# A change to a kernel

A Trainium2 kernel in raw Bass. Each change is traced through the code before it is run; then its result is given, and at the end why.

## The inputs

From the reference program:

~~~python
D_MODEL = 1024
BATCH = 1
SEQ = 1024
DEPTH = 2
DEC_BATCH = 1
DEC_SEQ = 64
PAST_LEN = 2048
CHUNK = 64
N_EVEN = (DEPTH + 1) // 2
N_ODD = DEPTH // 2
EPS = 1e-6
A_HEADS = 16
A_KV_HEADS = 4
A_HEAD_DIM = 64
A_GROUP = A_HEADS // A_KV_HEADS
A_WIDTH = A_HEADS * A_HEAD_DIM
WINDOW = 128
WIN_CHUNKS = -(-WINDOW // CHUNK)
WIN_ROWS = WIN_CHUNKS * CHUNK
B_HEADS = 4
B_DK = 128
B_DV = 256
B_WIDTH = B_HEADS * B_DV
B_LOWRANK = 16
B_GATE_NORM = 16.0
C_WIDTH = 1536
C_BLOCKS = 8
C_BLOCK = C_WIDTH // C_BLOCKS
CONV_W = 4
LRU_C = 8.0
MIX_EVEN = A_WIDTH + B_WIDTH
SPLIT_EVEN = (A_WIDTH, A_KV_HEADS * A_HEAD_DIM, A_KV_HEADS * A_HEAD_DIM,
              B_HEADS * B_DK, B_HEADS * B_DK, B_WIDTH, B_LOWRANK, MIX_EVEN)
IN_EVEN = sum(SPLIT_EVEN)
IN_ODD = 2 * C_WIDTH
kernel_name = "hybrid_swa_gla_rglru_stream_step"
~~~

The reference program's inputs, by name, type and shape:

~~~text
x_prompt: float32 [1, 1024, 1024]
x_sample: float32 [1, 64, 1024]
cache_swa_k: float32 [1, 1, 128, 4, 64]
cache_swa_v: float32 [1, 1, 128, 4, 64]
state_gla: float32 [1, 1, 4, 128, 256]
cache_conv: float32 [1, 1, 3, 1536]
state_lru: float32 [1, 1, 1536]
norm_even: float32 [1, 1024]
w_in_even: float32 [1, 1024, 5648]
w_gate_lr: float32 [1, 16, 512]
b_gate_lr: float32 [1, 512]
sinks: float32 [1, 16]
gla_norm: float32 [1, 256]
w_out_even: float32 [1, 2048, 1024]
norm_odd: float32 [1, 1024]
w_in_odd: float32 [1, 1024, 3072]
conv_w: float32 [1, 4, 1536]
conv_b: float32 [1, 1536]
w_rg_a: float32 [1, 8, 192, 192]
b_rg_a: float32 [1, 1536]
w_rg_i: float32 [1, 8, 192, 192]
b_rg_i: float32 [1, 1536]
lru_lambda: float32 [1, 1536]
w_out_odd: float32 [1, 1536, 1024]
norm_final: float32 [1024]
~~~

## The kernel

This version passes the check below. Parts that the changes do not touch are left out, as marked.

~~~python
from contextlib import ExitStack
import numpy as np
import concourse.bass as bass
from concourse import mybir
F32 = mybir.dt.float32
F32R = mybir.dt.float32r
ALU = mybir.AluOpType
ACT = mybir.ActivationFunctionType
AX = mybir.AxisListType
P = 128
DM = 1024
SEQ, DEC = 1024, 64
LIVE = SEQ + DEC
NCH = 3
CW = 364
TOK = NCH * CW
KD = DM // P
EPS = 1e-6
CHUNK = 64
A_HEADS, A_KV, A_DIM = 16, 4, 64
WIN = 128
B_HEADS, B_DK, B_DV, B_LOW = 4, 128, 256, 16
GATE_NORM = 16.0
CWID, CBLK, CONV_W = 1536, 192, 4
KC = CWID // P
EXT = CONV_W - 1
# ... lines 27 to 44 stand in the diff
VC_BLR = 24
VC_GN = 28
VC_SINK = 30
VC_C = 46
VB = 12
VC_ALL = VC_C + KC * VB
CC_ID, CC_ONE, CC_CAUSAL, CC_DIST = 0, 128, 256, 384
CC_SLOPE = CC_DIST + 2 * P
CC_ALL = CC_SLOPE + A_HEADS
NT = 9
ATT_UNITS = 2 * NT
ARENA = 14400
def one(t, k):
    return t[bass.ds(k, 1)].rearrange("a p n -> p (a n)")
def slot(t, k, a=0, b=None):
    return t[:, bass.ds(k, 1), a:t.shape[2] if b is None else b].rearrange("p a n -> p (a n)")
# ... lines 61 to 68 left out
def build_program(nc, xT, weights, vecs_d, consts_d, wlr_d, kc_d, vc_d, sg_d,
# ... lines 70 to 73 left out
    with ctx:
# ... lines 75 to 81 left out
        def sem(name):
            return ctx.enter_context(nc.semaphore(name))
        H = sb("H", [P, MIX, TOK], F32R)
        y_at = at_byte[0]
        Y = sb("Y", [P, MIX, TOK])
        Yr = sb("Yr", [P, MIX, TOK], F32R, at=y_at)
        raw = sb("raw", [P, 2, PIECE])
        w_hi = sb("w_hi", [P, 2, PIECE], F32R)
        w_lo = sb("w_lo", [P, 2, PIECE], F32R)
# ... lines 91 to 93 left out
        rT = sb("rT", [P, NT])
# ... lines 95 to 120 left out
        rb = part(ARENA - TOK, TOK)
# ... lines 122 to 129 left out
        PT = part(8072, 2, 512)
# ... lines 131 to 133 left out
        kT = Y[:, 14:16, :]
        E = part(0, TOK)
        Ei = part(TOK, TOK)
        qg = part(2 * TOK, TOK)
        kg = part(3 * TOK, TOK)
        kd = part(4 * TOK, TOK)
# ... lines 140 to 148 left out
        elast = part(o0 + 1792, LIVE // CHUNK)
# ... lines 150 to 155 left out
        ps = ctx.enter_context(nc.psum_tensor("ps", [P, 8, 512], F32))
        sets = [ps[:, 0:3, :], ps[:, 3:6, :]]
        def chunks(ap):
            return ap.rearrange("p (c n) -> p c n", c=NCH)
        def setv(s):
            return sets[s][:, :, 0:CW]
        ident = consts[:, CC_ID:CC_ID + P]
        ones = consts[:, CC_ONE:CC_ONE + P]
        causal = consts[:, CC_CAUSAL:CC_CAUSAL + P]
        dist = consts[:, CC_DIST:CC_DIST + 2 * P]
        w_in = [sem("w_in0"), sem("w_in1")]
        x_in = [sem(f"x_in{b}") for b in range(KD)]
        vecs_in, consts_in, wlr_in, vcache_in = sem("vecs_in"), sem("consts_in"), sem("wlr_in"), sem("vcache_in")
        k_all_in, kz_in, gstate_in = sem("k_all_in"), sem("kz_in"), sem("gstate_in")
# ... lines 170 to 176 stand in the diff
        bc_done, rb_done, rt_init, xn_done = sem("bc_done"), sem("rb_done"), sem("rt_init"), sem("xn_done")
        h_hi_done, h_lo_done = sem("h_hi_done"), sem("h_lo_done")
        v_done, v_free = sem("v_done"), sem("v_free")
        a_zeroed, vz_ready, gate_tanh = sem("a_zeroed"), sem("vz_ready"), sem("gate_tanh")
        gated, blr_ready, es_done = sem("gated"), sem("blr_ready"), sem("es_done")
        sink_neg, sink_cur = sem("sink_neg"), sem("sink_cur")
        s_done, s_free, mx_done, nm_done, ds_done = sem("s_done"), sem("s_free"), sem("mx_done"), sem("nm_done"), sem("ds_done")
        exp_done, den_done, rcp_done, p_done = sem("exp_done"), sem("den_done"), sem("rcp_done"), sem("p_done")
# ... lines 185 to 191 stand in the diff
        gds_done, s_upd, go_done, go_saved = sem("gds_done"), sem("s_upd"), sem("go_done"), sem("go_saved")
        sq2_done, gn_done, gn_std, gn_rstd, gs_done, bn_done, b_done = (sem(n) for n in (
            "sq2_done", "gn_done", "gn_std", "gn_rstd", "gs_done", "bn_done", "b_done"))
        y_hi_done, y_lo_done = sem("y_hi_done"), sem("y_lo_done")
        lam_act, nsp_ready, cur_ready, xc_zeroed = (sem(n) for n in (
# ... lines 197 to 204 stand in the diff
            for s in range(2):
# ... lines 206 to 226 stand in the diff
            with pool.Fori(1, PIECES // 2) as i:
                for s in range(2):
# ... lines 229 to 237 stand in the diff
                    for m, (lw, rx) in enumerate(((w_hi, rhs_hi), (w_lo, rhs_hi), (w_hi, rhs_lo))):
                        for c in range(NCH):
# ... lines 240 to 245 stand in the diff
            def in_block(s, st, piece, before):
                pe.wait_ge(drained[st], before)
                project(s, K8, piece, H_hi, H_lo, st).then_inc(piece_done, 1)
            def sum_squares(n):
                pe.wait_ge(acc_done, KD * (n + 1))
                for t in range(NT):
                    m = TOK - SEQ if t == NT - 1 else P
                    mm = pe.matmul(ps[0:m, 7, t:t + 1], acc[:, t * P:t * P + m], ones[:, 0:1], start=True, stop=True)
                mm.then_inc(ssq_done, 1)
            def broadcast(n, bank):
                pe.wait_ge(diag_done, n + 1)
                for t in range(NT):
                    m = TOK - SEQ if t == NT - 1 else P
                    dst = ps[:, bank, CW:CW + m] if t == NT - 1 else ps[:, 6 + t // 4, (t % 4) * P:(t % 4 + 1) * P]
# ... lines 260 to 278 stand in the diff
                mm = project(0, [k], PC_LR, H_hi, H_lo, 0, first=(k == 0), last=(k == KD - 1), at0=k, ready=(h_lo_done, 0))
                if k == KD - 1:
                    mm.then_inc(piece_done, 1)
            for k in range(3):
                low_rank_input(k)
            for k in K8:
                if k + 3 < KD:
                    low_rank_input(k + 3)
                b = project(1, [k], PC_K, H_hi, H_lo, 1, first=(k == 0), last=(k == KD - 1), at0=k)
            b.then_inc(piece_done, 1)
            pe.wait_ge(drained[0], 1)
            for k in K8:
                if k == 2:
                    sum_squares(0)
# ... lines 293 to 303 stand in the diff
            def scores(u, U):
                t, b = unit(u)
# ... lines 306 to 310 left out
                pe.matmul(ps[0:r, 3 + u % 2, :].rearrange("p (j n) -> p j n", j=2)[:, :, c0:c0 + k1 - k0],
# ... lines 312 to 316 left out
            def transposes(u, U):
# ... lines 318 to 320 left out
                for kt, _, rows in key_tiles(t):
                    for j in range(2):
                        mm = pe.transpose(ps[0:rows, 5 + u % 2, (2 * kt + j) * P:(2 * kt + j + 1) * P],
                                          Ssb[:, u % 3, j, kt * P:kt * P + rows], ident)
                mm.then_inc(pt_done, 1)
            def mix_values(u, U):
# ... lines 327 to 330 left out
                tiles = key_tiles(t)
                for n, (kt, tile, rows) in enumerate(tiles):
                    for j in range(2):
                        mm = pe.matmul(ps[:, 7, 0:r], Vz[0:rows, tile, 64 * (1 - j):64 * (1 - j) + P],
# ... lines 335 to 345 stand in the diff
                    if 0 <= s - 2 < ATT_UNITS:
# ... lines 347 to 368 stand in the diff
                for c in range(NCH):
                    mm = pe.matmul(sets[0][:, c, 0:CW], wlr_cur[:, :], blrT[:, c * CW:(c + 1) * CW],
# ... lines 371 to 389 stand in the diff
                    r = tile_rows(t)
                    if t >= 2:
                        pe.wait_ge(at_masked, T0 + t - 1)
                        pe.wait_ge(kdz_done, T0 + t - 1)
                    cols = slice(t * P, t * P + r)
                    pe.matmul(ps[0:r, t % 2, 0:r], kg[:, cols], qg[:, cols], start=True, stop=True).then_inc(at_done, 1)
                    pe.transpose(ps[0:r, 2 + 3 * (t % 2), 0:P], kd[:, cols], ident).then_inc(kdt_done, 1)
                def back(t):
# ... lines 398 to 412 left out
                    for e in range(2):
                        cols = slice(e * P, (e + 1) * P)
                        pe.matmul(ps[:, 3 + t % 2, e * P:e * P + r], Vb[0:r, t, cols], aT[0:r, t % 2, 0:r],
                                  start=True, stop=False)
                        for h in range(r // CHUNK):
# ... lines 418 to 421 left out
                            mm = pe.matmul(ps[:, 3 + t % 2, e * P + h * CHUNK:e * P + (h + 1) * CHUNK], state,
                                           qg[:, n * CHUNK:(n + 1) * CHUNK], start=False, stop=(h == r // CHUNK - 1))
                    mm.then_inc(go_done, 1)
# ... lines 425 to 427 left out
                        front(t + 1)
                    back(t)
# ... lines 430 to 444 stand in the diff
                        piece = base + 4 * i + 2 * half
                        if not half:
                            pe.wait_ge(drained[0], use[0] + i)
                        if first:
                            for k in range(3):
                                out_tile(0, kt, half, k, piece, ready)
                            for k in range(kt):
                                if k + 3 < kt:
                                    out_tile(0, kt, half, k + 3, piece, ready)
                                if k == 0 and not half:
                                    pe.wait_ge(drained[1], use[1])
                                out_tile(1, kt, half, k, piece + 1, ready)
                        else:
# ... lines 458 to 471 stand in the diff
            out_projection(8, PC_OE, USE_OE, 0)
            U_hi, U_lo = ur[:, 0, :, :], ur[:, 1, :, :]
            def odd_group(i, p, first=False):
                piece = PC_C + 2 * C_PCS * i + C_PCS * p
                u = [USE_C[st] + 12 * i + 6 * p for st in range(2)]
                G = 6 * i + 3 * p
                for n in range(3):
                    if first and n < 2:
# ... lines 480 to 493 stand in the diff
                        v = c_use(m, n)
# ... lines 495 to 504 stand in the diff
            odd_group(0, 1)
            with pe.Fori(1, 2) as i:
                for p in range(2):
                    odd_group(i, p)
            out_projection(6, PC_OO, USE_OO, MIX)
# ... lines 510 to 512 left out
        def _(act):
# ... lines 514 to 518 left out
            act.sem_inc(pt_free, 2)
# ... lines 520 to 572 left out
            def attend(g, more):
                U = ATT_UNITS * g
                for s in range(ATT_UNITS + 3):
                    if s < ATT_UNITS:
                        t, r3 = unit(s)[0], s % 3
                        r = tile_rows(t)
                        c0, c1 = key_cols(t)
                        act.wait_ge(ds_done, U + s + 1)
                        for j in range(2):
                            act.activation(Ssb[0:r, r3, j, c0:c1], Ssb[0:r, r3, j, c0:c1], ACT.Exp,
                                           bias=sm[0:r, r3, 2 + j:3 + j], scale=float(A_DIM) ** -0.5,
                                           accum_out=sm[0:r, r3, 6 + j:7 + j])
                        act.activation(sm[0:r, r3, 8:10], sm[0:r, r3, 4:6], ACT.Exp).then_inc(exp_done, 1)
                    if more and s in (5, 10):
                        gate_tanh_of(0, USE_A1[0] + 4 * g + s // 5)
                    if more and s == ATT_UNITS - 1:
                        load_keys(g + 1)
                    if 2 <= s < ATT_UNITS + 2:
                        u = s - 2
                        t, _ = unit(u)
                        r = tile_rows(t)
                        act.wait_ge(pt_done, U + u + 4)
                        act.wait_ge(o_done, U + u + 1)
                        if t == NT - 1:
                            for kt, rows in ((0, P), (1, DEC)):
                                last = act.activation(
                                    PT[0:rows, u % 2, 2 * kt * P:2 * (kt + 1) * P].rearrange(
                                        "p (j n) -> p j n", j=2)[:, :, 0:r],
                                    ps[0:rows, 5 + u % 2, 2 * kt * P:2 * (kt + 1) * P].rearrange(
                                        "p (j n) -> p j n", j=2)[:, :, 0:r], ACT.Copy)
                        else:
                            c = 2 * P if t == 0 else 0
                            last = act.activation(PT[:, u % 2, c:512], ps[:, 5 + u % 2, c:512], ACT.Copy)
                        last.then_inc(pt_free, 1)
# ... lines 607 to 611 left out
            def low_rank_in(h):
                act.dma_start(wlr_cur[:, :], one(wlr_d, h)).then_inc(wlr_in, 16)
                act.activation(cur_b[:, 0:1], vecs[:, bass.ds(VC_BLR + h, 1)], ACT.Copy).then_inc(bias_ready, 1)
            def log_gate(h):
                act.wait_ge(lora_done, h + 1)
                act.activation(chunks(E), setv(0), ACT.Abs, bias=cur_b[:, 0:1]).then_inc(z_act, 1)
                act.wait_ge(z_act, 3 * h + 1)
                act.activation(E, E, ACT.Exp, scale=-1.0).then_inc(z_act, 1)
                act.wait_ge(z_act, 3 * h + 2)
                act.activation(E, E, ACT.Ln, bias=1.0).then_inc(z_act, 1)
            def decays(h):
                act.wait_ge(gc_done, h + 1)
                act.activation(Ei, E, ACT.Exp, scale=-1.0 / GATE_NORM).then_inc(e_done, 1)
                act.wait_ge(e_done, 2 * h + 1)
                act.activation(E, E, ACT.Exp, scale=1.0 / GATE_NORM).then_inc(e_done, 1)
            act.wait_ge(vecs_in, 16)
            act.dma_start(wlr_cur[:, :], wlr_d[0]).then_inc(wlr_in, 16)
            act.activation(cur_b[:, 0:1], vecs[:, VC_BLR:VC_BLR + 1], ACT.Copy).then_inc(bias_ready, 1)
            act.wait_ge(bias_ready, 1)
            act.wait_ge(vz_ready, A_KV)
            act.wait_ge(o_free, A_KV * ATT_UNITS + 1)
            act.wait_ge(kdz_zeroed, 1)
            log_gate(0)
            decays(0)
# ... lines 636 to 656 stand in the diff
                    act.wait_ge(kdt_done, T0 + t + 1)
                    if t >= 2:
                        act.wait_ge(go_done, T0 + t - 1)
                    for h in range(tile_rows(t) // CHUNK):
                        rows = slice(h * CHUNK, (h + 1) * CHUNK)
                        mm = act.activation(kdz[rows, t % 2, h, :], ps[rows, 2 + 3 * (t % 2), 0:P], ACT.Copy)
                    mm.then_inc(kdz_done, 1)
                act.wait_ge(s_upd, 17 * i + 16)
                act.dma_start(one(gla_p_out, i), St[:, 16 % 3, :]).then_inc(gla_saved, 16)
                act.wait_ge(s_upd, 17 * i + 17)
                act.wait_ge(go_saved, T0 + NT)
# ... lines 668 to 677 stand in the diff
                    gate_tanh_b(1)
                    root()
                    act.wait_ge(b_done, i + 1)
                    return
                act.wait_ge(piece_done, PC_OE)
                for k in range(MIX):
# ... lines 684 to 687 left out
                    if k == MIX - 2:
                        act.wait_ge(b_done, B_HEADS)
                    act.activation(H[:, k, :], Y[:, k, :], ACT.Copy).then_inc(y_hi_done, 1)
# ... lines 691 to 723 left out
            with act.Fori(0, 2) as i:
                for p in range(2):
                    piece = PC_C + 2 * C_PCS * i + C_PCS * p
                    u = [USE_C[st] + 12 * i + 6 * p for st in range(2)]
                    G = 6 * i + 3 * p
                    act.wait_ge(cur_ready, 2 * i + p + 1)
                    for n in range(3):
                        act.wait_ge(cv_done, G + n + 1)
# ... lines 732 to 738 stand in the diff
                        if m:
                            act.wait_ge(c_scan, 2 * G + 2 * m)
                        act.activation(chunks(ti), setv(vi % 2), ACT.Tanh, bias=cur_n[:, m, 3:4], scale=0.5)\
                           .then_inc(drained[vi % 2], 1)
                        act.wait_ge(drained[vr % 2], u[vr % 2] + vr // 2 + 1)
                        act.activation(aa, tr, ACT.Exp, bias=cur_n[:, m, 0:1], scale=cur_n[:, m, 0:1]).then_inc(c_a, 1)
                        if m:
                            act.wait_ge(c_y, G + m)
                        act.activation(th, tr, ACT.Tanh, bias=cur_n[:, m, 1:2], scale=cur_n[:, m, 1:2])
                        act.wait_ge(c_a, 2 * G + 2 * m + 1)
                        act.activation(sa, aa, ACT.Square).then_inc(c_a, 1)
                        act.wait_ge(c_w, G + m + 1)
                        act.activation(th, th, ACT.Sqrt).then_inc(c_sqrt, 1)
# ... lines 752 to 764 stand in the diff
            for b in range(KD):
                act.wait_ge(xn_done, b + 1)
# ... lines 767 to 769 left out
            act.wait_ge(gla_saved, 32 * B_HEADS)
            act.wait_ge(k_saved, 32)
            act.wait_ge(v_saved, 32)
        @block.vector
        def _(dve):
            dve.sem_inc(s_free, 2)
            dve.sem_inc(o_free, 1)
            dve.memset(acc, 0.0).then_inc(acc_zero, 1)
            dve.memset(rT[:, :], 1.0).then_inc(rt_init, 1)
# ... lines 779 to 782 left out
            def norm_factors(n):
                dve.wait_ge(ssq_done, n + 1)
                parts = [(slice(0, P), slice(0, NT - 1)), (slice(0, TOK - SEQ), slice(NT - 1, NT))]
                for r, c in parts:
                    mm = dve.tensor_scalar(rT[r, c], ps[r, 7, c], 1.0 / DM, EPS, ALU.mult, ALU.add)
                mm.then_inc(ms_done, 1)
                dve.wait_ge(std_done, n + 1)
                for r, c in parts:
                    mm = dve.reciprocal(rT[r, c], rT[r, c])
# ... lines 792 to 829 left out
            def q_in(b, st, piece):
                dve.wait_ge(piece_done, piece + 1)
                dve.tensor_tensor(chunks(q[:, b, :]), setv(st), chunks(rb), ALU.mult).then_inc(drained[st], 1)
            def attend(g, more):
# ... lines 834 to 841 left out
                for s in range(ATT_UNITS + 4):
                    if s >= 4:
                        u = s - 4
                        t, b = unit(u)
                        r = tile_rows(t)
# ... lines 847 to 852 stand in the diff
                            gate_in(0, piece, 2 * g + (s // 5 + 1))
                        else:
                            q_in(s // 5 - 3, 0, piece)
                    if s < ATT_UNITS:
# ... lines 857 to 861 left out
                        for j in range(2):
                            last = dve.scalar_tensor_tensor(
                                Ssb[0:r, r3, j, c0:c1], dist[0:r, c0:c1], cur_sink[0:r, 2, 2 * b + j:2 * b + j + 1],
                                ps[0:r, 3 + s % 2, j * 256 + c0:j * 256 + c1], ALU.mult, ALU.add)
                        last.then_inc(s_free, 1)
# ... lines 867 to 905 left out
            dve.wait_ge(k_saved, 32)
            dve.wait_ge(vz_ready, A_KV)
            dve.memset(Y[:, KD:MIX, LIVE:TOK], 0.0).then_inc(y_zeroed, 1)
            dve.wait_ge(y_zeroed, 1)
            dve.memset(kdz, 0.0).then_inc(kdz_zeroed, 1)
            def log_gate(h, use):
                dve.wait_ge(z_act, 3 * h + 1)
                dve.tensor_scalar(chunks(Ei), setv(0), cur_b[:, 0:1], 0.0, ALU.add, ALU.min).then_inc(drained[0], 1)
                dve.wait_ge(z_act, 3 * h + 3)
                dve.wait_ge(drained[0], use)
                dve.tensor_tensor(Ei, Ei, E, ALU.subtract).then_inc(z_sub, 1)
                dve.wait_ge(z_sub, h + 1)
                for c in range(0, TOK, CHUNK):
# ... lines 919 to 952 stand in the diff
                    r = tile_rows(t)
                    dve.wait_ge(at_done, T0 + t + 1)
                    if t >= 2:
                        dve.wait_ge(go_done, T0 + t - 1)
                    dve.tensor_tensor(aT[0:r, t % 2, 0:r], ps[0:r, t % 2, 0:r], causal[0:r, 0:r], ALU.mult)\
# ... lines 958 to 965 left out
                for t in range(NT):
# ... lines 967 to 970 left out
                    for h in range(tile_rows(t) // CHUNK):
# ... lines 972 to 979 left out
                        state = Sst if t == NT - 1 else St[:, n % 3, :]
                        dve.scalar_tensor_tensor(St[:, (n + 1) % 3, :], state, elast[:, n:n + 1],
# ... lines 982 to 988 stand in the diff
                    dve.wait_ge(b_gate, 2 * i + n + 1)
                    dve.scalar_tensor_tensor(gs[:, n, :], tb[:, n, :], 1.0, gs[:, n, :], ALU.add, ALU.mult)\
                       .then_inc(gs_done, 1)
                def mean_square():
                    dve.wait_ge(gn_done, i + 1)
                    dve.tensor_scalar(chunks(kd), setv(1), 1.0 / B_DV, EPS, ALU.mult, ALU.add)\
                       .then_inc(drained[1], 1)
                def root_inverse():
                    dve.wait_ge(gn_std, i + 1)
                    dve.reciprocal(kd, kd).then_inc(gn_rstd, 1)
                def scale():
# ... lines 1000 to 1013 left out
                if not last:
                    mean_square()
# ... lines 1016 to 1021 stand in the diff
                    if k == 2:
                        mean_square()
# ... lines 1024 to 1026 left out
                    if k == 10:
                        scale()
# ... lines 1029 to 1153 left out
def kernel(**inputs):
# ... lines 1155 to 1157 left out
    w_in, w_oe = f["w_in_even"][0], f["w_out_even"][0]
# ... lines 1159 to 1161 left out
    def columns(piece, w, cols):
        kt = w.shape[0] // P
        W[piece, :, :kt * P] = w[:, cols].reshape(kt, P, P).transpose(1, 0, 2).reshape(P, kt * P)
    def values(piece, w, c):
        v = w[:, c:c + 256].reshape(2, 4, P, 256).transpose(0, 2, 1, 3).reshape(2, P, PIECE)
        W[piece:piece + 2] = v
    def block_of(c):
        return np.arange(c, c + P)
    values(PC_V, w_in, OFF_V)
    columns(PC_LR, w_in, block_of(OFF_LR))
    for b in range(2):
        columns(PC_K + b, w_in, block_of(OFF_K + b * P))
    for g in range(A_KV):
        for b in range(2):
            columns(PC_A + A_PCS * g + b, w_in, block_of(OFF_G + (2 * g + b) * P))
# ... lines 1177 to 1187 stand in the diff
            columns(PC_OE + at, w_oe[half * 8 * P:(half + 1) * 8 * P], block_of(m * P))
            columns(PC_OO + at, w_oo[half * 6 * P:(half + 1) * 6 * P], block_of(m * P))
    for g in range(4):
        a = PC_C + C_PCS * g
        for n in range(3):
            columns(a + n, w_ino, block_of((3 * g + n) * P))
            columns(a + 4 + 2 * n, w_ino, block_of(CWID + (3 * g + n) * P))
        for n, name in enumerate(("w_rg_a", "w_rg_i")):
            both = np.zeros((3 * P, 3 * P), dt)
            for b in range(2):
                sl = slice(b * CBLK, (b + 1) * CBLK)
# ... lines 1199 to 1205 stand in the diff
    xT[:, :, SEQ:LIVE] = f["x_sample"][0].T.reshape(KD, P, DEC)
    vecs = np.zeros((P, VC_ALL), dt)
    for n, name in enumerate(("norm_even", "norm_odd", "norm_final")):
# ... lines 1209 to 1257 left out
~~~

## The check

Each version is built for the chip and then run in the instruction-level simulator with its race detector on. The run must end, and the outputs must be finite and agree with the reference within bounds. A version can fail by a data race, a semaphore race, a deadlock, NaN or inf, wrong values, a read of memory that it has not written, or a refusal by the build. The simulator fills memory that was never written with NaN and refuses most reads of bytes that still belong to an earlier tile. The race detector takes semaphore waits and drains, with what follows from them, as order. Queue order serves between TensorE's matmuls and transposes, except in the row-tile case below; on another engine it does not order a compute instruction's write after an earlier compute instruction's read, whatever the distance. It also counts as data races, when nothing orders them, two engines on one PSUM bank and 32-partition quadrant, reads included; two matmuls from different row tiles of one tiling mode into one bank and quadrant; and two Pool instructions in which different Q7 cores both read or both write the same 16 partitions, the cores being counted from each operand's start partition. A wait on an engine's compute instruction covers its earlier compute instructions. Most reads of SBUF or PSUM bytes last written under another tensor's name are refused, padding included.

## Change 1, to the kernel above

~~~diff
--- before.py
+++ after.py
@@ -27,18 +27,20 @@
 MIX = 16
 OFF_Q, OFF_K, OFF_V, OFF_BQ, OFF_BK, OFF_BV, OFF_LR, OFF_G = 0, 1024, 1280, 1536, 2048, 2560, 3584, 3600
 PIECE = 1024
-PC_LR, PC_K, PC_V = 0, 1, 4
-PC_A, A_PCS = 6, 4
-PC_B, B_PCS = PC_A + A_KV * A_PCS, 6
-PC_OE = PC_B + B_HEADS * B_PCS
+PC_LR, PC_K, PC_V = 0, 1, 3
+PC_A, A_PCS = 5, 4
+PC_B0 = PC_A + A_KV * A_PCS
+PC_B, B_PCS = PC_B0 + 2, 6
+PC_OE = PC_B + B_HEADS * B_PCS - 2
 PC_C, C_PCS = PC_OE + 2 * KD, 9
 PC_OO = PC_C + 4 * C_PCS
-PIECES = PC_OO + 2 * KD
+PIECES = PC_OO + 2 * KD + 1
+HALF = PIECE // 2
 USE_A = (2, 1)
 USE_A1 = (USE_A[0] + 2, USE_A[1] + 2)
-USE_B = (USE_A1[0] + 4 * (A_KV - 1), USE_A1[1])
-USE_B1 = (USE_B[0] + 1, USE_B[1])
-USE_OE = (USE_B1[0] + 3 * B_HEADS, USE_B1[1] + 3 * B_HEADS)
+USE_B0 = USE_A1[0] + 4 * (A_KV - 1)
+USE_B = (USE_B0 + 3, USE_A1[1])
+USE_OE = (USE_B[0] + 3 * B_HEADS - 2, USE_B[1] + 3 * B_HEADS - 1)
 USE_C = (USE_OE[0] + 4, USE_OE[1] + 4)
 USE_OO = (USE_C[0] + 24, USE_C[1] + 24)
 VC_N = (0, 8, 16)
@@ -170,7 +172,8 @@
         res_in = [sem("res_in0"), sem("res_in1")]
         x1_saved, k_saved, v_saved, gla_saved = sem("x1_saved"), sem("k_saved"), sem("v_saved"), sem("gla_saved")
         small_saved, y_saved = sem("small_saved"), sem("y_saved")
-        w_hi_done, w_split, piece_done = sem("w_hi_done"), sem("w_split"), sem("piece_done")
+        w_hi_done, w_split = sem("w_hi_done"), sem("w_split")
+        half_done, piece_done = sem("half_done"), sem("piece_done")
         drained = [sem("drained0"), sem("drained1")]
         acc_zero, sq_done, acc_done, ssq_done = sem("acc_zero"), sem("sq_done"), sem("acc_done"), sem("ssq_done")
         ms_done, std_done, rt_done, diag_done = sem("ms_done"), sem("std_done"), sem("rt_done"), sem("diag_done")
@@ -185,7 +188,7 @@
         pt_done, pt_free, o_done, o_free = sem("pt_done"), sem("pt_free"), sem("o_done"), sem("o_free")
         bias_ready, lora_done, z_act, z_neg, z_sub, gc_done = (sem(n) for n in (
             "bias_ready", "lora_done", "z_act", "z_neg", "z_sub", "gc_done"))
-        e_done, kd_done, s0_ready, b_gate = sem("e_done"), sem("kd_done"), sem("s0_ready"), sem("b_gate")
+        q_ready, k0_ready, e_done, kd_done, s0_ready, b_gate = sem("q_ready"), sem("k0_ready"), sem("e_done"), sem("kd_done"), sem("s0_ready"), sem("b_gate")
         el_done, kt_done, y_zeroed = sem("el_done"), sem("kt_done"), sem("y_zeroed")
         at_done, kdt_done, at_masked, kdz_done, kdz_zeroed = (sem(n) for n in (
             "at_done", "kdt_done", "at_masked", "kdz_done", "kdz_zeroed"))
@@ -197,8 +200,8 @@
             "lam_act", "nsp_ready", "cur_ready", "xc_zeroed"))
         cv_step, cv_done, u_hi_done, u_lo_done, cvo_done = (sem(n) for n in (
             "cv_step", "cv_done", "u_hi_done", "u_lo_done", "cvo_done"))
-        c_tanh, c_gates, c_a, c_w, c_sqrt, c_iu, c_b, c_scan, c_gy, c_y, lro_done = (sem(n) for n in (
-            "c_tanh", "c_gates", "c_a", "c_w", "c_sqrt", "c_iu", "c_b", "c_scan", "c_gy", "c_y", "lro_done"))
+        c_tanh, c_a, c_w, c_sqrt, c_iu, c_b, c_scan, c_gy, c_y, lro_done = (sem(n) for n in (
+            "c_tanh", "c_a", "c_w", "c_sqrt", "c_iu", "c_b", "c_scan", "c_gy", "c_y", "lro_done"))
         block = ctx.enter_context(nc.Block())
         @block.sync
         def _(sp):
@@ -206,21 +209,23 @@
                 sp.dma_start(raw[:, s, :], weights[s]).then_inc(w_in[s], 16)
             with sp.Fori(1, PIECES // 2) as i:
                 for s in range(2):
-                    sp.wait_ge(w_split, 2 * i + (s - 1))
+                    sp.wait_ge(w_split, 4 * i + 2 * (s - 1))
                     sp.dma_start(raw[:, s, :], one(weights, 2 * i + s)).then_inc(w_in[s], 16)
         @block.gpsimd
         def _(pool):
             def split(i, s, first):
                 pool.wait_ge(w_in[s], 16 * i + 16)
-                if not first:
-                    pool.wait_ge(piece_done, 2 * i + (s - 1))
-                pool.tensor_tensor(w_hi[:, s, :].rearrange("p (k n) -> p k n", n=P),
-                                   raw[:, s, :].rearrange("p (k n) -> p k n", n=P), every_tile_ones,
-                                   ALU.mult).then_inc(w_hi_done, 1)
-                pool.wait_ge(w_hi_done, 2 * i + (s + 1))
-                pool.tensor_tensor(w_lo[:, s, :], raw[:, s, :], w_hi[:, s, :].bitcast(F32),
-                                   ALU.subtract).then_inc(w_split, 1)
-            every_tile_ones = ones.rearrange("p (k n) -> p k n", k=1).to_broadcast([P, PIECE // P, P])
+                for h in range(2):
+                    cols = slice(h * HALF, (h + 1) * HALF)
+                    if not first:
+                        pool.wait_ge((half_done, piece_done)[h], 2 * i + (s - 1))
+                    pool.tensor_tensor(w_hi[:, s, cols].rearrange("p (k n) -> p k n", n=P),
+                                       raw[:, s, cols].rearrange("p (k n) -> p k n", n=P), every_tile_ones,
+                                       ALU.mult).then_inc(w_hi_done, 1)
+                    pool.wait_ge(w_hi_done, 4 * i + (2 * s + h + 1))
+                    pool.tensor_tensor(w_lo[:, s, cols], raw[:, s, cols], w_hi[:, s, cols].bitcast(F32),
+                                       ALU.subtract).then_inc(w_split, 1)
+            every_tile_ones = ones.rearrange("p (k n) -> p k n", k=1).to_broadcast([P, HALF // P, P])
             pool.wait_ge(consts_in, 16)
             for s in range(2):
                 split(0, s, True)
@@ -229,9 +234,10 @@
                     split(i, s, False)
         @block.tensor
         def _(pe):
-            def project(s, kts, piece, rhs_hi, rhs_lo, st, first=True, last=True, at0=0, ready=None):
-                pe.wait_ge(w_split, piece + 1)
+            def project(s, kts, piece, rhs_hi, rhs_lo, st, first=True, last=True, at0=0, ready=None, half_end=3):
                 for n, k in enumerate(kts):
+                    if (at0 + n) % 4 == 0:
+                        pe.wait_ge(w_split, 2 * piece + ((at0 + n) // 4 + 1))
                     if ready is not None:
                         pe.wait_ge(ready[0], ready[1] + k + 1)
                     w = slice((at0 + n) * P, (at0 + n + 1) * P)
@@ -240,6 +246,8 @@
                             mm = pe.matmul(sets[st][:, c, 0:CW], lw[:, s, w], rx[:, k, c * CW:(c + 1) * CW],
                                            start=(first and n == 0 and m == 0),
                                            stop=(last and n == len(kts) - 1 and m == 2))
+                    if at0 + n == half_end:
+                        mm.then_inc(half_done, 1)
                 return mm
             H_hi, H_lo = H[:, 0:KD, :], H[:, KD:2 * KD, :]
             K8 = range(KD)
@@ -260,19 +268,22 @@
                     mm = pe.matmul(dst, ones, diag[:, t, 0:m], start=True, stop=True)
                 mm.then_inc(bc_done, 1)
             def project_v(piece, base):
-                pe.wait_ge(w_split, piece + 2)
                 for t in range(NT):
                     m = TOK - SEQ if t == NT - 1 else P
                     if t >= 2:
                         pe.wait_ge(v_free, base + t - 1)
                     for k in K8:
+                        if t == 0 and k % 2 == 0:
+                            pe.wait_ge(w_split, 2 * piece + (k // 2 + 1))
                         wk = slice((k % 4) * 256, (k % 4) * 256 + 256)
+                        s = 1 - k // 4
                         for n, (lx, rw) in enumerate(((H_hi, w_hi), (H_hi, w_lo), (H_lo, w_hi))):
-                            mm = pe.matmul(ps[0:m, 6 + t % 2, 0:256], lx[:, k, t * P:t * P + m], rw[:, k // 4, wk],
+                            mm = pe.matmul(ps[0:m, 6 + t % 2, 0:256], lx[:, k, t * P:t * P + m], rw[:, s, wk],
                                            start=(k == 0 and n == 0), stop=(k == KD - 1 and n == 2))
+                        if t == NT - 1 and k % 2:
+                            mm.then_inc((half_done, piece_done)[k // 2 % 2], 1)
                     if t < NT - 1:
                         mm.then_inc(v_done, 1)
-                mm.then_inc(piece_done, 2)
             pe.sem_inc(pt_done, 3)
             pe.sem_inc(o_done, 2)
             def low_rank_input(k):
@@ -293,11 +304,11 @@
                 if k == 6:
                     broadcast(0, 5)
                 a = project(0, [k], PC_K + 1, H_hi, H_lo, 0, first=(k == 0), last=(k == KD - 1), at0=k)
-            a.then_inc(piece_done, 2)
+            a.then_inc(piece_done, 1)
             pe.wait_ge(rb_done, 1)
             project_v(PC_V, 0)
             for n in range(A_PCS):
-                in_block(n % 2, n % 2, PC_A + n, USE_A[n % 2] + n // 2)
+                in_block(1 - n % 2, n % 2, PC_A + n, USE_A[n % 2] + n // 2)
             pe.wait_ge(v_free, NT)
             pe.wait_ge(drained[1], USE_A1[1])
             pe.wait_ge(a_zeroed, 3)
@@ -335,11 +346,12 @@
                                        PT[0:rows, u % 2, (2 * kt + j) * P:(2 * kt + j) * P + r],
                                        start=(n == 0 and j == 0), stop=(n == len(tiles) - 1 and j == 1))
                 mm.then_inc(o_done, 1)
-            def attend(g, more):
+            def attend(g, blocks, steps):
                 pe.wait_ge(drained[0], USE_A1[0] + 4 * g)
                 pe.wait_ge(kz_in, 32 * g + 32)
                 pe.wait_ge(vz_ready, g + 1)
                 U = ATT_UNITS * g
+                tiles = -(-3 * KD // steps)
                 for s in range(ATT_UNITS + 3):
                     if s < ATT_UNITS:
                         scores(s, U + s)
@@ -347,22 +359,26 @@
                         transposes(s - 2, U + (s - 2))
                     if s >= 3:
                         mix_values(s - 3, U + (s - 3))
-                    if more and s < 20:
-                        n, f = s // 5, s % 5
+                    if s < blocks * steps:
+                        n, f = s // steps, s % steps
+                        piece = PC_A + A_PCS * (g + 1) + n
                         if f == 0:
                             pe.wait_ge(drained[0], USE_A1[0] + 4 * g + n)
-                            pe.wait_ge(w_split, PC_A + A_PCS * (g + 1) + n + 1)
-                        for x in range(5 * f, min(5 * f + 5, 3 * KD)):
+                        for x in range(tiles * f, min(tiles * (f + 1), 3 * KD)):
                             k, m = x // 3, x % 3
+                            if k % 4 == 0 and m == 0:
+                                pe.wait_ge(w_split, 2 * piece + (k // 4 + 1))
                             lw, rx = ((w_hi, H_hi), (w_lo, H_hi), (w_hi, H_lo))[m]
                             for c in range(NCH):
-                                mm = pe.matmul(sets[0][:, c, 0:CW], lw[:, n % 2, k * P:(k + 1) * P],
+                                mm = pe.matmul(sets[0][:, c, 0:CW], lw[:, 1 - n % 2, k * P:(k + 1) * P],
                                                rx[:, k, c * CW:(c + 1) * CW], start=(x == 0), stop=(x == 3 * KD - 1))
-                        if f == 4:
+                            if (k, m) == (3, 2):
+                                mm.then_inc(half_done, 1)
+                        if f == steps - 1:
                             mm.then_inc(piece_done, 1)
             with pe.Fori(0, A_KV - 1) as g:
-                attend(g, True)
-            attend(A_KV - 1, False)
+                attend(g, A_PCS, 5)
+            attend(A_KV - 1, 2, 9)
             def low_rank(h, before):
                 pe.wait_ge(wlr_in, 16 * h + 16)
                 pe.wait_ge(drained[0], before)
@@ -371,19 +387,18 @@
                                    start=True, stop=True)
                 mm.then_inc(lora_done, 1)
             pe.wait_ge(blr_ready, 1)
-            low_rank(0, USE_B[0])
+            low_rank(0, USE_B0 + 2)
             pe.wait_ge(pt_free, A_KV * ATT_UNITS + 2)
             pe.wait_ge(o_free, A_KV * ATT_UNITS + 1)
-            with pe.Fori(0, B_HEADS) as i:
-                u0, u1 = USE_B1[0] + 3 * i, USE_B1[1] + 3 * i
+            def gla_head(i, last):
+                u0, u1 = USE_B[0] + 3 * i, USE_B[1] + 3 * i
                 piece = PC_B + B_PCS * i
-                in_block(0, 0, piece, u0)
-                in_block(1, 1, piece + 1, u1)
-                low_rank(i + 1, u0 + 1)
-                project_v(piece + 2, NT * (i + 1))
-                pe.wait_ge(kd_done, i + 1)
-                pe.wait_ge(drained[0], u0 + 2)
-                pe.wait_ge(drained[1], u1 + 1)
+                if not last:
+                    low_rank(i + 1, u0)
+                project_v(piece, NT * (i + 1))
+                pe.wait_ge(q_ready, i + 1)
+                if not last:
+                    pe.wait_ge(drained[0], u0 + 1)
                 pe.wait_ge(v_free, NT * (i + 2))
                 T0 = NT * i
                 def front(t):
@@ -430,15 +445,22 @@
                 pe.wait_ge(go_saved, T0 + NT)
                 pe.wait_ge(at_masked, T0 + NT)
                 pe.wait_ge(kdz_done, T0 + NT)
-                in_block(0, 1, piece + 4, u1 + 1)
-                in_block(1, 0, piece + 5, u0 + 2)
-                pe.wait_ge(drained[1], u1 + 2)
+                u0 = u0 if last else u0 + 1
+                in_block(1, 1, piece + 2, u1)
+                in_block(0, 0, piece + 3, u0)
+                pe.wait_ge(drained[1], u1 + 1)
                 pe.wait_ge(sq2_done, i + 1)
                 for c in range(NCH):
                     for e in range(2):
                         mm = pe.matmul(sets[1][:, c, 0:CW], ones, sq2[:, e, c * CW:(c + 1) * CW],
                                        start=(e == 0), stop=(e == 1))
                 mm.then_inc(gn_done, 1)
+                if not last:
+                    in_block(1, 0, piece + 4, u0 + 1)
+                    in_block(0, 1, piece + 5, u1 + 2)
+            with pe.Fori(0, B_HEADS - 1) as i:
+                gla_head(i, False)
+            gla_head(B_HEADS - 1, True)
             def out_projection(kt, base, use, ready):
                 def pair(i, first):
                     for half in range(2):
@@ -458,14 +480,14 @@
                             for s in range(2):
                                 if s and not half:
                                     pe.wait_ge(drained[1], use[1] + i)
-                                project(s, range(half * kt, (half + 1) * kt), piece + s, H, Yr, s,
+                                project(1 - s, range(half * kt, (half + 1) * kt), piece + s, H, Yr, s,
                                         first=not half, last=half == 1).then_inc(piece_done, 1)
                 pair(0, True)
                 with pe.Fori(1, KD // 2) as i:
                     pair(i, False)
             def out_tile(s, kt, half, k, piece, ready):
                 row = half * kt + k
-                mm = project(s, [row], piece, H, Yr, s, first=(row == 0), last=(row == 2 * kt - 1), at0=k,
+                mm = project(1 - s, [row], piece, H, Yr, s, first=(row == 0), last=(row == 2 * kt - 1), at0=k,
                              ready=(y_lo_done, ready))
                 if k == kt - 1:
                     mm.then_inc(piece_done, 1)
@@ -480,14 +502,14 @@
                         for k in K8:
                             if (n, k) == (1, 4):
                                 broadcast(1, 2)
-                            mm = project(n, [k], piece + n, H_hi, H_lo, n, first=(k == 0), last=(k == KD - 1),
+                            mm = project(1 - n, [k], piece + n, H_hi, H_lo, n, first=(k == 0), last=(k == KD - 1),
                                          at0=k, ready=(h_lo_done, KD))
                         mm.then_inc(piece_done, 1)
                         if n == 0:
                             sum_squares(1)
                         continue
                     pe.wait_ge(drained[n % 2], u[n % 2] + n // 2)
-                    project((p + n) % 2, K8, piece + n, H_hi, H_lo, n % 2).then_inc(piece_done, 1)
+                    project((p + n + 1) % 2, K8, piece + n, H_hi, H_lo, n % 2).then_inc(piece_done, 1)
                 for m in range(3):
                     kts = ((0, 1), (0, 1, 2), (1, 2))[m]
                     for n in range(2):
@@ -495,10 +517,10 @@
                         pe.wait_ge(drained[v % 2], u[v % 2] + v // 2)
                         if n == 0 and m < 2:
                             pe.wait_ge(u_lo_done, G + 2 + m)
-                        project((p + 3 + 2 * m) % 2, kts, piece + 3 + 2 * m, U_hi, U_lo, v % 2,
-                                at0=n * len(kts)).then_inc(piece_done if n else c_gates, 1)
+                        project((p + 2 * m) % 2, kts, piece + 3 + 2 * m, U_hi, U_lo, v % 2, at0=4 * n,
+                                half_end=None).then_inc(piece_done if n else half_done, 1)
                     v = c_use(m, 2)
-                    in_block((p + 4 + 2 * m) % 2, v % 2, piece + 4 + 2 * m, u[v % 2] + v // 2)
+                    in_block((p + 1 + 2 * m) % 2, v % 2, piece + 4 + 2 * m, u[v % 2] + v // 2)
             pe.wait_ge(drained[0], USE_C[0])
             pe.wait_ge(drained[1], USE_C[1] - 1)
             odd_group(0, 0, first=True)
@@ -636,21 +658,21 @@
             def head(i, last):
                 piece = PC_B + B_PCS * i
                 act.dma_start(Sst, one(sg_d, i)).then_inc(gstate_in, 16)
-                low_rank_in(i + 1)
-                act.wait_ge(bias_ready, i + 2)
-                act.wait_ge(kd_done, i + 1)
-                act.wait_ge(drained[1], USE_B1[1] + 3 * i + 1)
-                act.wait_ge(el_done, i + 1)
-                log_gate(i + 1)
+                if not last:
+                    low_rank_in(i + 1)
+                    act.wait_ge(bias_ready, i + 2)
                 for t in range(NT):
+                    if not last and t == 5:
+                        act.wait_ge(q_ready, i + 1)
+                        log_gate(i + 1)
                     r = tile_rows(t)
                     if t < NT - 1:
                         act.wait_ge(v_done, (NT - 1) * (i + 1) + t + 1)
                     else:
-                        act.wait_ge(piece_done, piece + 4)
+                        act.wait_ge(piece_done, piece + 2)
                     act.activation(Vb[0:r, t, :], ps[0:r, 6 + t % 2, 0:256], ACT.Copy,
-                               scale=rT[0:r, t:t + 1]).then_inc(v_free, 1)
-                    if t == 4:
+                                   scale=rT[0:r, t:t + 1]).then_inc(v_free, 1)
+                    if not last and t == 5 + 2:
                         decays(i + 1)
                 T0 = NT * i
                 for t in range(NT):
@@ -668,10 +690,11 @@
                 act.dma_start(one(gla_s_out, i), St[:, 17 % 3, :]).then_inc(gla_saved, 16)
                 act.activation(sq2, Y[:, bass.ds(2 * i + 8, 2), :], ACT.Square).then_inc(sq2_done, 1)
                 def gate_tanh_b(n):
-                    act.wait_ge(drained[1 - n], (USE_B1[1] + 3 * i + 2, USE_B1[0] + 3 * i + 3)[n])
+                    use = (USE_B[1] + 3 * i + 1, USE_B[0] + 3 * i + (1 if last else 2))[n]
+                    act.wait_ge(drained[1 - n], use)
                     act.activation(tb[:, n, :], gs[:, n, :], ACT.Tanh, scale=0.5).then_inc(b_gate, 1)
                 def root():
-                    act.wait_ge(drained[1], USE_B1[1] + 3 * i + 3)
+                    act.wait_ge(drained[1], USE_B[1] + 3 * i + 2)
                     act.activation(kd, kd, ACT.Sqrt).then_inc(gn_std, 1)
                 gate_tanh_b(0)
                 if not last:
@@ -732,7 +755,7 @@
                         act.activation(ur[:, 0, n, :], U[:, n, :], ACT.Copy).then_inc(u_hi_done, 1)
                     for m in range(3):
                         vr, vi, vg = (c_use(m, n) for n in range(3))
-                        act.wait_ge(c_gates, G + m + 1)
+                        act.wait_ge(half_done, piece + 4 + 2 * m)
                         act.activation(chunks(tr), setv(vr % 2), ACT.Tanh, bias=cur_n[:, m, 2:3], scale=0.5)\
                            .then_inc(drained[vr % 2], 1)
                         act.wait_ge(piece_done, piece + 4 + 2 * m)
@@ -752,13 +775,13 @@
                         act.wait_ge(c_b, G + m + 1)
                         act.wait_ge(drained[vg % 2], u[vg % 2] + vg // 2 + 1)
                         act.activation(gc, cgz, ACT.Tanh, scale=0.5).then_inc(c_tanh, 1)
-                    act.wait_ge(c_y, G + 3)
-            act.wait_ge(lro_done, 12)
+            act.wait_ge(piece_done, PC_OO)
+            with act.Fori(0, KC - 1) as k:
+                act.activation(slot(H, k), slot(Y, k), ACT.Copy).then_inc(y_hi_done, 1)
+            act.wait_ge(c_y, KC)
+            act.activation(H[:, KC - 1, :], Y[:, KC - 1, :], ACT.Copy).then_inc(y_hi_done, 1)
             act.dma_start(conv_out, cvo[:, :, :]).then_inc(small_saved, 16)
             act.dma_start(lru_out, lro[:, :, :]).then_inc(small_saved, 16)
-            act.wait_ge(piece_done, PC_OO)
-            with act.Fori(0, KC) as k:
-                act.activation(slot(H, k), slot(Y, k), ACT.Copy).then_inc(y_hi_done, 1)
             out_residual(x1_d, USE_OO, 2 * KD, False)
             norm_roots(2)
             norm_copy(2, 2)
@@ -847,6 +870,13 @@
                         dve.wait_ge(o_done, U + u + 3)
                         y = slot(Y, 2 * g + b, t * P, t * P + r)
                         dve.tensor_tensor(y, ps[:, 7, 0:r], y, ALU.mult).then_inc(o_free, 1)
+                    if not more and s in (9, 18):
+                        n = s // 9 - 1
+                        if n == 0:
+                            dve.wait_ge(k_saved, 32)
+                        dve.wait_ge(piece_done, PC_B0 + n + 1)
+                        dve.tensor_tensor(chunks(kT[:, n, :]), setv(0), chunks(rb), ALU.mult)\
+                           .then_inc(drained[0], 1)
                     if more and s and s % 5 == 0:
                         piece = PC_A + A_PCS * (g + 1) + (s // 5 - 1)
                         if s < 15:
@@ -919,34 +949,34 @@
                     e = min(c + CHUNK, TOK)
                     last = dve.tensor_tensor_scan(E[:, c:e], ones[:, 0:e - c], Ei[:, c:e], 0.0, ALU.mult, ALU.add)
                 last.then_inc(gc_done, 1)
-            log_gate(0, USE_B[0] + 1)
+            def decays(h):
+                dve.wait_ge(e_done, 2 * h + 2)
+                dve.tensor_copy(elast, E[:, 0:LIVE].rearrange("p (c n) -> p c n", n=CHUNK)[:, :, CHUNK - 1])\
+                   .then_inc(el_done, 1)
+            def k_to_ends(h):
+                dve.tensor_tensor(kd[:, 0:LIVE].rearrange("p (c n) -> p c n", n=CHUNK),
+                                  kg[:, 0:LIVE].rearrange("p (c n) -> p c n", n=CHUNK),
+                                  elast.rearrange("p (c n) -> p c n", n=1).to_broadcast([P, LIVE // CHUNK, CHUNK]),
+                                  ALU.mult).then_inc(kd_done, 1)
+            log_gate(0, USE_B0 + 3)
+            decays(0)
+            dve.tensor_tensor(kg, kT[:, 0, :], Ei, ALU.mult).then_inc(k0_ready, 1)
+            dve.wait_ge(k0_ready, 1)
+            dve.wait_ge(el_done, 1)
+            k_to_ends(0)
+            dve.wait_ge(kd_done, 1)
+            dve.scalar_tensor_tensor(qg, kT[:, 1, :], float(B_DK) ** -0.5, E, ALU.mult, ALU.mult).then_inc(q_ready, 1)
             def split_mix(k):
                 dve.wait_ge(y_hi_done, k + 1)
                 dve.tensor_tensor(Yr[:, k, :], Y[:, k, :], H[:, k, :].bitcast(F32), ALU.subtract)\
                    .then_inc(y_lo_done, 1)
             def head(i, last):
-                u0, u1 = USE_B1[0] + 3 * i, USE_B1[1] + 3 * i
+                u0, u1 = USE_B[0] + 3 * i, USE_B[1] + 3 * i
                 piece = PC_B + B_PCS * i
                 dve.memset(St[:, 0, :], 0.0).then_inc(s0_ready, 1)
-                dve.wait_ge(e_done, 2 * i + 2)
-                dve.tensor_copy(elast, E[:, 0:LIVE].rearrange("p (c n) -> p c n", n=CHUNK)[:, :, CHUNK - 1])\
-                   .then_inc(el_done, 1)
-                dve.wait_ge(el_done, i + 1)
-                dve.tensor_tensor(Ei, Ei, rb, ALU.mult).then_inc(es_done, 1)
-                dve.tensor_tensor(E, E, rb, ALU.mult).then_inc(es_done, 1)
-                dve.wait_ge(es_done, 2 * i + 2)
-                dve.wait_ge(piece_done, piece + 1)
-                dve.tensor_tensor(chunks(kg), setv(0), chunks(Ei), ALU.mult).then_inc(drained[0], 1)
-                dve.wait_ge(drained[0], u0 + 1)
-                dve.tensor_tensor(kd[:, 0:LIVE].rearrange("p (c n) -> p c n", n=CHUNK),
-                                  kg[:, 0:LIVE].rearrange("p (c n) -> p c n", n=CHUNK),
-                                  elast.rearrange("p (c n) -> p c n", n=1).to_broadcast([P, LIVE // CHUNK, CHUNK]),
-                                  ALU.mult).then_inc(kd_done, 1)
-                dve.wait_ge(piece_done, piece + 2)
-                dve.scalar_tensor_tensor(chunks(qg), setv(1), float(B_DK) ** -0.5, chunks(E), ALU.mult, ALU.mult)\
-                   .then_inc(drained[1], 1)
-                dve.wait_ge(drained[1], u1 + 1)
-                log_gate(i + 1, u0 + 2)
+                if not last:
+                    dve.wait_ge(q_ready, i + 1)
+                    log_gate(i + 1, u0 + 1)
                 T0 = NT * i
                 dve.wait_ge(s0_ready, i + 1)
                 def mask(t):
@@ -982,7 +1012,7 @@
                                                  ps[:, 6 + h, 0:256], ALU.mult, ALU.add).then_inc(s_upd, 1)
                 save(NT - 1)
                 def gate_in(n):
-                    dve.wait_ge(piece_done, piece + 5 + n)
+                    dve.wait_ge(piece_done, piece + 3 + n)
                     dve.tensor_tensor(chunks(gs[:, n, :]), setv(1 - n), chunks(rb), ALU.mult)\
                        .then_inc(drained[1 - n], 1)
                 def gate(n):
@@ -1016,6 +1046,21 @@
                     gate(1)
                     root_inverse()
                     scale()
+                    decays(i + 1)
+                    dve.wait_ge(el_done, i + 2)
+                    dve.tensor_tensor(Ei, Ei, rb, ALU.mult).then_inc(es_done, 1)
+                    dve.tensor_tensor(E, E, rb, ALU.mult).then_inc(es_done, 1)
+                    dve.wait_ge(es_done, 2 * i + 2)
+                    dve.wait_ge(piece_done, piece + 5)
+                    dve.tensor_tensor(chunks(kg), setv(0), chunks(Ei), ALU.mult).then_inc(drained[0], 1)
+                    dve.wait_ge(drained[0], u0 + 3)
+                    k_to_ends(i + 1)
+                    dve.wait_ge(kd_done, i + 2)
+                    dve.wait_ge(piece_done, piece + 6)
+                    dve.scalar_tensor_tensor(chunks(qg), setv(1), float(B_DK) ** -0.5, chunks(E), ALU.mult, ALU.mult)\
+                       .then_inc(drained[1], 1)
+                    dve.wait_ge(drained[1], u1 + 3)
+                    dve.sem_inc(q_ready, 1)
                     dve.wait_ge(gla_saved, 32 * i + 32)
                     return
                 for k in range(MIX):
@@ -1177,11 +1222,12 @@
             columns(PC_A + A_PCS * g + 2 + b, w_in, block_of(OFF_Q + (2 * g + b) * P))
     for h in range(B_HEADS):
         a = PC_B + B_PCS * h
-        columns(a, w_in, block_of(OFF_BK + h * P))
-        columns(a + 1, w_in, block_of(OFF_BQ + h * P))
-        values(a + 2, w_in, OFF_BV + h * B_DV)
+        kq = a - 2 if h else PC_B0
+        columns(kq, w_in, block_of(OFF_BK + h * P))
+        columns(kq + 1, w_in, block_of(OFF_BQ + h * P))
+        values(a, w_in, OFF_BV + h * B_DV)
         for b in range(2):
-            columns(a + 4 + b, w_in, block_of(OFF_G + (8 + 2 * h + b) * P))
+            columns(a + 2 + b, w_in, block_of(OFF_G + (8 + 2 * h + b) * P))
     for m in range(KD):
         for half in range(2):
             at = 4 * (m // 2) + 2 * half + m % 2
@@ -1199,7 +1245,7 @@
                 both[sl, sl] = f[name][0, 2 * g + b]
             for m, kts in enumerate(((0, 1), (0, 1, 2), (1, 2))):
                 for x, kt in enumerate(kts):
-                    at = n * len(kts) + x
+                    at = 4 * n + x
                     W[a + 3 + 2 * m, :, at * P:(at + 1) * P] = both[kt * P:(kt + 1) * P, m * P:(m + 1) * P]
     xT = np.zeros((KD, P, TOK), dt)
     xT[:, :, :SEQ] = f["x_prompt"][0].T.reshape(KD, P, SEQ)
~~~

### Trace

1. Hunks in order.
 - Constants: no pad piece after PC_K; PC_B0 holds head 0's k and q; PIECES gets a tail piece; USE_* are recomputed.
 - Semaphores: half_done, q_ready and k0_ready are added, c_gates goes.
 - SP and Pool: the weight split works by half pieces.
 - PE: half waits and increments, slot parity, project_v, attend with blocks/steps, gla_head (next k and q at the head's end).
 - Act: log_gate moved to t == 5, the odd group waits on half_done, the c_y and lro_done waits go, the final H copies start earlier.
 - DVE: kT reused for k and q, E/kg/kd/qg built earlier.
 - Host: columns reordered.

2. Piece numbers. PC_V=3, PC_A=5, PC_B0=21, PC_B=23, PC_OE=23+24-2=45, PC_C=61, PC_OO=97, PIECES=114 (even). Head i uses 23+6i: v at +0,+1, gates at +2,+3, next k,q at +4,+5. The last head ends at 44, so piece_done reaches 45. Host: head 1's k is a-2=27=23+4. These agree.

3. Slot parity. Piece 3 is in slot 1, and project_v takes `s = 1 - k // 4`. PC_A=5 takes slot `1 - n % 2`. 45 and 97 are odd, with `1 - s`. Odd group p=0: 61 gives (0+0+1)%2=1; gates 64 give slot 0; 65 gives 1. p=1: 70 gives 0, 73 gives 1. All match.

4. Split counts. Piece 2i+s gives w_hi_done 4i+2s+h+1 and w_split 2·piece+h+1. SP for i=1,s=0 waits w_split 2, which is piece 0 split whole. Pool for piece 2 waits half_done 1, then piece_done 1. For tail piece 113 (i=56,s=1) both waits are 112, and PE supplies 113. The last SP load is index 113, inside the array if it is sized by PIECES. No stall.

5. Does every piece raise half_done exactly once, in order? LR's k=3 is issued before K's k=3. Projects of 8 or 6 tiles do so at 3. project_v at t=8: k=1 half, k=3 piece, k=5 half, k=7 piece; a half of 512 columns is two k tiles. Gate pieces pass half_end=None, and n=0 increments half_done after tiles 0..2, with n=1 at tiles 4..6, matching the host's `4 * n + x`. Act's `half_done, piece + 4 + 2 * m` is then exactly that gate. PE matmuls complete in program order, so the counts are sound.

6. Is mm valid in attend(3, 2, 9)? tiles = ceil(24/9) = 3. f=7 covers x 21..23; f=8 has range(24, 24), empty. At s=8 `mm.then_inc(piece_done, 1)` acts on the matmul of x=23 from s=7, which has no increment of its own. The name is bound, the product is complete there, and piece_done comes slightly earlier. With steps=5, f=4 covers 20..23. Harmless as far as the printed code shows.

7. kT in the last attend. DVE waits k_saved 32 and piece_done 22 at s=9, and 23 at s=18. PE passed kz_in 128 before these matmuls, so any key load is over. PE waits drained[0] 16, 17, then low_rank(0) waits 18. Could the later `dve.memset(Y[:, KD:MIX, LIVE:TOK]` race with the kT write of s=18? If mix_values(17) waits for o_free of unit 16, issued after that write, DVE's o_done wait for unit 17 brings the order back; the mix wait is left out. Both are writes on DVE. The tail is zero either way, and the name is Y throughout.

8. Early kg, kd and qg at head 0 lie on attention's arena. DVE has passed e_done 2, which follows lora_done 1; PE issued low_rank(0) after all of attend, and Act's decays follow all its attention work. Reads there are finished. kg waits e_done, kd waits k0_ready and el_done, qg waits kd_done.

9. drained by hand. USE_B=(19,3). Head 0: low_rank waits 19, log_gate gives 20; gate block 1 waits drained[1] 3, gives 4; gate block 2 waits 20, gives 21; gn waits 4, mean_square gives 5; k waits 21, gives 22; q waits 5, gives 6. Head 1 starts at (22,6). Last head (28,12): no low rank, gate gives 29, set 1 ends at 14. USE_OE=(29,14). Correct, as are Act's uses 4, 21 and 29.

10. Does a head race with the next? E is rewritten at Act's t == 5 after q_ready i+1. The sem_inc follows waits for drained[1] u1+3 and kd_done, so it is not an early signal. In k_to_ends kd is overwritten after scale reads it; el_done i+2 is from a copy issued after scale, which covers it. elast's earlier readers are covered by go_saved at PE, then piece_done. es_done is 2i+2 and kd_done i+2, both right. Banks 6 and 7: project_v of the next head follows go_saved T0+9. DVE's read of set 0 follows Act's Abs through z_act, so no bank pair meets.

11. Cycle test: Act copies t=0..4, then runs log_gate, which needs PE's earlier low_rank only. PE at t=7 waits v_free for t=5, after log_gate. decays after t=7 need gc_done from DVE, which needs z_act and its own drain. PE at the head's end needs DVE's gate and mean_square drains, which come before DVE waits for pieces +4 and +5. No cycle.

12. The removed `act.wait_ge(c_y, G + 3)`: th at m=0 of the next group has no c_y wait of its own. Act first waits cur_ready and cv_done of that group. Pool and SP print no such work, so these come from DVE; if issued after the old group's last y, they cover it. The DVE lines are left out.

13. The final copies: rows 0..10 of Y need c_y 11. Act waited c_y G+m = 11 at m=2 of the last group. Row 11 waits c_y 12. H is free once piece_done is 97. The lru_out DMA lost lro_done 12; c_y 12 covers lro only if DVE writes it before its last y. Those lines are left out too.

14. Weighing: every printed count, slot and bank closes. The riskiest new access is DVE's k_to_ends write of kd, closed by `dve.wait_ge(el_done, i + 2)`. What remains is a possible data race on lro or th resting on unseen DVE order, and nothing printed shows one. The forecast is a pass.

Verdict before the run: it passes the check (chance of passing: 75 in 100).

### Result

The version passed the check.

## Why change 1 passed

A near version deadlocked:

~~~text
DeadlockException: Deadlock detected!
simulate(): machine quiescent with 6 timeline(s) still parked — deadlock:
  Core 0: PE waits for ACT, ACT waits for DVE, DVE waits for PE.
  The program has branches, so an instruction said to be still to come may never run.
  Core 0: PE is stuck at I-3433 (EventSemaphore, just before kernel.py:246): drained0 (Sem129) is 29 and must be >= 30. ACT I-7839 (Activation, kernel.py:764) would add 1, but comes 47 instructions after I-7755, where ACT is stuck; 15 more instructions would add to it.
[cut]
~~~

From that version to this one:

~~~diff
--- before.py
+++ after.py
@@ -41,5 +41,5 @@
 USE_B0 = USE_A1[0] + 4 * (A_KV - 1)
 USE_B = (USE_B0 + 3, USE_A1[1])
-USE_OE = (USE_B[0] + 3 * B_HEADS - 1, USE_B[1] + 3 * B_HEADS - 1)
+USE_OE = (USE_B[0] + 3 * B_HEADS - 2, USE_B[1] + 3 * B_HEADS - 1)
 USE_C = (USE_OE[0] + 4, USE_OE[1] + 4)
 USE_OO = (USE_C[0] + 24, USE_C[1] + 24)
~~~

The easiest place to break was the number of times each PSUM set is drained, because the last head no longer does the same work as the others.

By the code, `USE_B` is (19, 3). On `drained[0]`, heads 0 to 2 add three each: `log_gate`, the gate block with n = 1, and the `kg` product. The last head adds only the gate block, so the total is 19 + 9 + 1 = 29. On `drained[1]`, heads 0 to 2 add three each (gate block n = 0, `mean_square`, `qg`) and the last adds two, so the total is 3 + 9 + 2 = 14. The line `USE_OE = (USE_B[0] + 3 * B_HEADS - 2, USE_B[1] + 3 * B_HEADS - 1)` gives exactly (29, 14).

The near version subtracts only 1 for set 0 and so asks for 30. Its message prints `drained0` at 29, "must be >= 30". The stuck wait is likely the first `pe.wait_ge(drained[0], use[0] + i)` of `out_projection(8, PC_OE, USE_OE, 0)`. The activation that would add 1 lies 47 instructions beyond the place where ACT is stuck, and the message closes the circle through DVE back to PE. The deciding rule is arithmetic from the code: a wait must not ask for more increments than can happen before it.

On a chip. No chip run of this version is shown, and a pass in the simulator leaves that open.

The trace in hindsight. The forecast was right. Step 9 decided it: its count of 29 for set 0 is the value the near run turns on.

Step 11 is false where `log_gate` "needs PE's earlier low_rank only": Act also runs `act.wait_ge(q_ready, i + 1)`, which DVE supplies before it starts head i, so there is still no cycle. Step 5 is false in "after tiles 0..2" and "at tiles 4..6": that holds for m = 1, while m = 0 and m = 2 use two tiles, 0..1 and 4..5.

Steps 7, 12 and 13 rested partly on left-out lines, and step 12 guessed that DVE raises `cur_ready` and `cv_done`. The pass settles, for the simulator, the doubts on `th`, `lro` and the `kT` tail.

To carry over. When a loop's last trip is peeled and does less work, recount every semaphore per trip and compare the total with each later base constant, separately for each PSUM set.
